# A change to a kernel

A Trainium2 kernel in raw Bass. Each change is traced through the code before it is run; then its result is given, and at the end why.

## The inputs

From the reference program:

~~~python
D_MODEL = 2048
BATCH = 1
SEQ = 512
DEPTH = 1
DEC_BATCH = 8
DEC_SEQ = 4
PAST_LEN = 2048
PAGE_SIZE = 128
HEAD_DIM = 128
NSA_HEADS = D_MODEL // (2 * HEAD_DIM)
NSA_KV_HEADS = 2
NSA_GROUP = NSA_HEADS // NSA_KV_HEADS
NSA_WIDTH = NSA_HEADS * HEAD_DIM
NSA_BLOCK = 64
NSA_TOP_N = 16
NSA_WINDOW = 512
GDN_HEADS = D_MODEL // (2 * HEAD_DIM)
GDN_WIDTH = GDN_HEADS * HEAD_DIM
GDN_CONV = 4
GDN_CHUNK = 64
MIX_WIDTH = NSA_WIDTH + GDN_WIDTH
D_FF = (11 * D_MODEL) // 4
FFN_CONV = 3
KV_COLS = NSA_KV_HEADS * 2 * HEAD_DIM
IN_COLS = NSA_WIDTH + 3 * KV_COLS + 3 * NSA_HEADS + 4 * GDN_WIDTH + 2 * GDN_HEADS
DN_ALPHA = (2 * DEPTH) ** 0.25
DN_BETA = (8 * DEPTH) ** -0.25
LN_EPS = 1e-5
NORM_EPS = 1e-6
NEG = -1e30
FORCE = 1e4
SLC_QBLOCK = 64
WIN_QBLOCK = 128
kernel_name = 'hybrid_nsa_gdn_decoder_step'
F32 = jnp.float32
~~~

The reference program's inputs, by name, type and shape:

~~~text
x_prompt: float32 [1, 512, 2048]
x_sample: float32 [8, 4, 2048]
cache_cmp_kv: float32 [1, 160, 128, 2, 2, 128]
cache_slc_kv: float32 [1, 160, 128, 2, 2, 128]
cache_win_kv: float32 [1, 8, 512, 2, 2, 128]
state_gdn: float32 [1, 8, 8, 128, 128]
state_gdn_conv: float32 [1, 8, 3, 3072]
state_ffn_conv: float32 [1, 8, 2, 5632]
page_table: int32 [8, 16]
w_in: float32 [1, 2048, 6696]
w_o: float32 [1, 2048, 2048]
cmp_pe: float32 [1, 64, 2, 128]
cmp_w1: float32 [1, 2, 8192, 128]
cmp_w2: float32 [1, 2, 128, 128]
gdn_conv_w: float32 [1, 4, 3072]
gdn_a_log: float32 [1, 8]
gdn_dt_bias: float32 [1, 8]
gdn_norm_g: float32 [1, 128]
ln1_g: float32 [1, 2048]
ln1_b: float32 [1, 2048]
ffn_w_up: float32 [1, 2048, 11264]
ffn_conv_w: float32 [1, 3, 5632]
ffn_w_down: float32 [1, 5632, 2048]
ln2_g: float32 [1, 2048]
ln2_b: float32 [1, 2048]
~~~

## The kernel

This version passes the check below. Parts that the changes do not touch are left out, as marked.

~~~python
import numpy as np
import concourse.bass as bass
# ... lines 3 to 8 stand in the diff
AX = mybir.AxisListType.X
P = 128
DM = 2048
SEQ = 512
# ... lines 13 to 18 stand in the diff
HD = 128
H, KVH = 8, 2
GRP = H // KVH
# ... lines 22 to 26 left out
KT = DM // P
FF = 11 * DM // 4
FT = FF // P
QT = SEQ // P
KVC = KVH * 2 * HD
# ... lines 32 to 35 left out
O_AB = O_Z + GH * HD
G_FIRST = O_GATE // 512
G_ALL = (O_AB - 3 * H) // 512
ALPHA = 2.0 ** 0.25
# ... lines 40 to 84 left out
class Count:
    def __init__(self, eng, sem, base=0):
        self.eng, self.sem, self.base, self.n = eng, sem, base, 0
    def link(self, ins):
# ... lines 89 to 94 stand in the diff
        held = []
        def sem(name):
            held.append(nc.alloc_semaphore(name=name))
            return held[-1]
# ... lines 99 to 102 left out
        def sb(ctx, name, shape, dt=F32):
            return ctx.enter_context(nc.sbuf_tensor(name, shape, dt))
        def banks(ctx, name):
            return [ctx.enter_context(nc.psum_tensor(f"{name}{i}", [P, 512], F32)) for i in range(8)]
# ... lines 107 to 110 left out
        CS = sb(top, "consts", [P, C_N])
        GAB = sb(top, "gab", [P, QT + 1, 40])
        def cst(name, rows=P):
# ... lines 114 to 119 stand in the diff
        c_sem = sem("consts_in")
        with ExitStack() as ph:
            xn = sb(ph, "x_nat", [P, QT + 1, DM])
            ps = banks(ph, "a")
            x_in, tr, ev_v, ev_a = (sem(n) for n in ("x_in", "x_tr", "x_ev_v", "x_ev_a"))
            block = ph.enter_context(nc.Block())
            @block.sync
            def _(sp):
                sp.dma_start(CS[:, :], C_dram[:, 0:C_N]).then_inc(c_sem, 16)
                sp.dma_start(xn[:, 0:QT, :], A["x_prompt"][0].rearrange("(t p) d -> p t d", p=P)).then_inc(x_in, 16)
                sp.dma_start(xn[0:NS, QT, :], A["x_sample"].rearrange("b t d -> (b t) d")).then_inc(x_in, 16)
                sp.wait_ge(ev_v, 10)
                sp.wait_ge(ev_a, 10)
            @block.tensor
            def _(pe):
                pe.wait_ge(c_sem, 16)
                pe.wait_ge(x_in, 32)
                for u in range(20):
                    tt, kg = u // 4, u % 4
                    n = P if tt < QT else NS
                    if u >= 8:
                        pe.wait_ge(ev_v if u % 2 == 0 else ev_a, (u - 8) // 2 + 1)
# ... lines 142 to 154 left out
            def _(dve):
                evac(dve, nc.vector.tensor_copy, 0, ev_v)
            @block.scalar
            def _(act):
                evac(act, nc.scalar.copy, 1, ev_a)
# ... lines 160 to 171 stand in the diff
            block = ph.enter_context(nc.Block())
            @block.sync
            def _(sp):
                for n in range(4):
                    sp.dma_start(W[:, n], W_in[:, :, n * P:(n + 1) * P]).then_inc(w_in[n], 16)
                sp.dma_start(S_xt.rearrange("k p n -> p k n"), XT[:]).then_inc(gs, 16)
                sp.dma_start(WG[:, :, 0:24], W_in[:, :, O_GATE:O_QKV]).then_inc(wg, 16)
                sp.dma_start(WG[:, :, 24:40], W_in[:, :, O_AB:O_AB + 16]).then_inc(wg, 16)
                sp.dma_start(par[:, 0, :], A["gdn_a_log"].partition_broadcast(P)[:, 0, :]).then_inc(small, 16)
                sp.dma_start(par[:, 1, :], A["gdn_dt_bias"].partition_broadcast(P)[:, 0, :]).then_inc(small, 16)
# ... lines 182 to 202 stand in the diff
                    n = P if tt < QT else NS
                    for k in range(KT):
                        last = nc.tensor.matmul(ps[4 if tt < QT else 5][0:n, (tt % QT) * 40:(tt % QT) * 40 + 40], XT[:, k, tt * P:tt * P + n], WG[:, k],
                                                start=k == 0, stop=k == KT - 1)
# ... lines 207 to 221 stand in the diff
                    act.wait_ge(st_out[n], 16 * G_ALL + 16)
                ch = Count(act, ach)
# ... lines 224 to 230 left out
                nc.scalar.activation(GAB[:, 0:QT, 0:24], GAB[:, 0:QT, 0:24], ACT.Sigmoid)
                nc.scalar.activation(GAB[0:NS, QT, 0:24], GAB[0:NS, QT, 0:24], ACT.Sigmoid).then_inc(smd, 1)
# ... lines 233 to 240 stand in the diff
                for rows, tiles in ((P, range(QT)), (NS, [QT])):
                    a, b = tiles[0], tiles[-1] + 1
# ... lines 243 to 248 left out
                for rows, tiles in ((P, range(QT)), (NS, [QT])):
# ... lines 250 to 253 left out
                    ch.link(nc.vector.scalar_tensor_tensor(GAB[0:rows, a:b, 24:32], v[:, :, 0:8], -1.0, ea, ALU.mult, ALU.mult))
        main.close()
# ... lines 256 to 267 stand in the diff
                sp.wait_ge(ev_v, 8)
                sp.wait_ge(ev_a, 7)
                for i in range(3):
                    cols = slice(i * KVC, (i + 1) * KVC)
                    sp.dma_start(O[2 + i][0, 0].rearrange("(t p) g c d -> p t (g c d)", p=P), NAT[:, 0:QT, cols]).then_inc(out, 16)
                    if i < 2:
                        sp.dma_start(O[8 + i][0].rearrange("b t g c d -> (b t) (g c d)"), NAT[0:NS, QT, cols]).then_inc(out, 16)
                    else:
                        for b in range(B):
                            sp.dma_start(O[10][0, b, WIN - T:WIN].rearrange("t g c d -> t (g c d)"),
                                         NAT[b * T:(b + 1) * T, QT, cols]).then_inc(out, 16)
                sp.wait_ge(out, 16 * (2 * B + 5))
            @block.tensor
            def _(pe):
                pe.wait_ge(kv_in, 16)
                for u in range(15):
                    tt, i = u // 3, u % 3
                    n = P if tt < QT else NS
                    if u >= 8:
                        pe.wait_ge(ev_v if u % 2 == 0 else ev_a, (u - 8) // 2 + 1)
# ... lines 288 to 293 stand in the diff
                    n = P if tt < QT else NS
                    eng.wait_ge(tr, u + 1)
                    copy(NAT[0:n, tt, i * KVC:(i + 1) * KVC], ps[u % 8][0:n, :]).then_inc(s, 1)
            @block.vector
            def _(dve):
                evac(dve, nc.vector.tensor_copy, 0, ev_v)
# ... lines 300 to 305 stand in the diff
        top.enter_context(att)
        CK = sb(att, "ck", [P, B, NB, KVH])
        CV = sb(att, "cv", [NB, B, KVH, HD])
# ... lines 309 to 311 left out
        with ExitStack() as ph:
# ... lines 313 to 321 left out
            xn_in = [sem(f"xn_in{i}") for i in range(RG)]
            w_in4, pn_in, tr, ev_a, ev_v, acc, peb, hid, ckv, out4, pt_in = (sem("c_" + n) for n in (
# ... lines 324 to 329 left out
            def _(sp):
                sp.dma_start(PT[:, :], A["page_table"].rearrange("(o b) n -> o (b n)", o=1)).then_inc(pt_in, 16)
                sp.dma_start(XN[:, 0:NX - 1], O[2][0, 0].rearrange("(q t) g c d -> t q (g c d)", t=PAGE)).then_inc(pn_in, 16)
                for n in range(2):
                    for g in range(KVH):
                        sp.dma_start(XN[n * BLK:(n + 1) * BLK, NX - 1, g * 2 * HD:(g + 1) * 2 * HD],
                                     A["cmp_pe"][0].rearrange("t c d -> t (c d)")).then_inc(pn_in, 16)
                for c in range(2):
                    sp.dma_start(W1[:, c], A["cmp_w1"][0, c].rearrange("(t d) e -> d t e", d=HD)).then_inc(w_in4, 16)
                sp.dma_start(W2[:], A["cmp_w2"][0].rearrange("c e d -> e c d")).then_inc(w_in4, 16)
# ... lines 340 to 438 left out
        with ExitStack() as ph:
            lo, hi = AT["dist"][0], AT["slope"][1]
# ... lines 441 to 465 left out
            def _(sp):
                sp.dma_start(CP[:, :], C_dram[:, lo:hi]).then_inc(kv_in, 16)
                for i in range(2):
                    for g in range(KVH):
                        r = R_KV + KVC * (i + 1) + g * 2 * HD
                        sp.dma_start(K[:, i, g], S_proj[r:r + P, 0:SEQ]).then_inc(kv_in, 16)
                        sp.dma_start(V[:, :, i, g, :], O[3 + i][0, 0, :, g, 1].rearrange("(t p) d -> p t d", p=P)).then_inc(kv_in, 16)
                sp.dma_start(Q[:, :], S_proj[0:P, 0:SEQ]).then_inc(q_in, 16)
                with sp.Fori(1, H) as h:
                    sp.wait_ge(s_ready, h * NJ)
                    sp.dma_start(Q[:, :], S_proj[bass.ds(h * P, P), 0:SEQ]).then_inc(q_in, 16)
                sp.wait_ge(o_out, 2 + H * QT)
# ... lines 478 to 547 left out
            def _(dve):
# ... lines 549 to 560 left out
                with dve.Fori(0, H) as h:
# ... lines 562 to 565 left out
                    for j in range(NJ + 1):
                        if j < NJ:
# ... lines 568 to 573 left out
                            ins = nc.vector.scalar_tensor_tensor(s, ps[j % 3][:, 0:w], SCALE, bias, ALU.mult, ALU.add)
# ... lines 575 to 583 left out
        with ExitStack() as ph:
            lo, hi = AT["ali_s"][0], AT["same_q"][1]
# ... lines 586 to 656 left out
            def _(gp):
                nc.gpsimd.memset(GR[:], 0.0).then_inc(gz, 1)
                nc.gpsimd.memset(QS[:], 0.0).then_inc(gz, 1)
# ... lines 660 to 770 left out
            def _(dve):
# ... lines 772 to 778 left out
                def chunk(G, c):
                    dve.wait_ge(s_task, G * NT + UN * (c + 1) + 4)
                    dst = SW[:, 0:WIN] if c == 4 else SC[:, c * 512:(c + 1) * 512]
                    bias = cp("ali_w", 0, WIN) if c == 4 else cp("ali_s", c * 512, (c + 1) * 512)
                    nc.vector.scalar_tensor_tensor(dst, ps[2 + c % 2][:, :], SCALE, bias, ALU.mult, ALU.add).then_inc(s_free, 1)
# ... lines 784 to 844 left out
        CW = 3 * GH * HD
        NL = 7
        QC = QT
        with ExitStack() as ph:
            lo, hi = AT["upto"][0], AT["s_batch"][1]
# ... lines 850 to 855 left out
            RAW = sb(ph, "conv_rows", [3 * B + 4, CW])
            CB = sb(ph, "conv_cols", [P, 3, GH, 3 * B + 4])
            E = sb(ph, "ext", [P, 3, SEQ + 3])
            ES = sb(ph, "ext_s", [P, 3, B, T + 3])
            CT = sb(ph, "conv_out", [P, 3, TOK])
            TAIL = sb(ph, "conv_tail", [P, 3, 3 + 3 * B])
            TO = sb(ph, "conv_tail_rows", [3 + 3 * B, 3, HD])
# ... lines 863 to 896 left out
            SN = sb(ph, "states_new", [P, B, HD])
# ... lines 898 to 910 left out
            def col(tile, rows, h, off=0, tiles=slice(0, QT)):
# ... lines 912 to 914 left out
            def _(sp):
# ... lines 916 to 919 left out
                with sp.Fori(0, GH) as h:
# ... lines 921 to 925 left out
                    cols = bass.ds(h * HD, HD)
# ... lines 927 to 935 left out
            def _(gp):
                nc.gpsimd.memset(E[:, :, 0:3], 0.0).then_inc(s7("zero"), 1)
                gp.wait_ge(s7("c_in"), 64)
                def load(h):
                    for i in range(3):
                        q = QKV[:, i, bass.ds(h, 1)]
                        gp.dma_start(E[:, i, 3:], q[:, :, 0:SEQ].rearrange("p o n -> p (o n)")).then_inc(s7("e_in"), 16)
                        gp.dma_start(ES[:, i, :, 3:], q[:, :, SEQ:].rearrange("p o (b t) -> p (o b) t", t=T)).then_inc(s7("e_in"), 16)
# ... lines 944 to 1132 left out
            def _(dve):
                dve.sem_inc(s7("fin"), 1)
# ... lines 1135 to 1151 left out
                with dve.Fori(0, GH) as h:
# ... lines 1153 to 1156 left out
                    for j in range(4):
                        for i in range(3):
                            w = CB[:, i, h1, 3 * B + j]
                            o, x = CT[:, i, 0:SEQ], E[:, i, j:j + SEQ]
                            os_, xs = CT[:, i, SEQ:].rearrange("p (b t) -> p b t", t=T), ES[:, i, :, j:j + T]
# ... lines 1162 to 1170 left out
                    nc.vector.tensor_copy(TAIL[:, :, 3:].rearrange("p i (b j) -> p i b j", j=3), ES[:, :, :, T:T + 3]).then_inc(s7("conv"), 1)
# ... lines 1172 to 1221 left out
                    for l in range(1, NL):
# ... lines 1223 to 1227 left out
                        if l < NL - 1:
                            nc.vector.tensor_tensor(ttf, ttf, ps[3][:, :], ALU.subtract)
                            nc.vector.tensor_tensor(tif, tif, ps[2][:, :], ALU.subtract).then_inc(s7("inv"), 1)
                        else:
                            nc.vector.tensor_tensor(ttf, ttf, ps[3][:, :], ALU.subtract).then_inc(s7("inv_end"), 1)
# ... lines 1233 to 1249 left out
                    for k in range(2):
                        half = SN[:, 4 * k:4 * k + 4].rearrange("p b v -> p (b v)")
# ... lines 1252 to 1264 left out
                    out = MIX[:, bass.ds(h + H, 1)]
                    nc.vector.scalar_tensor_tensor(out[:, :, 0:SEQ].rearrange("p o n -> p (o n)"), ps[0][:, :], NG_[:, 0:1], ZT[:, 0:SEQ], ALU.mult, ALU.mult)
# ... lines 1267 to 1273 stand in the diff
                MU = sb(ph, tag + "_mu", [P, TOK])
                RS = sb(ph, tag + "_rs", [P, TOK])
                GB = sb(ph, tag + "_gb", [P, 2, KT])
# ... lines 1277 to 1282 stand in the diff
                    with nc.allow_non_contiguous_dma("small columns"):
# ... lines 1284 to 1289 stand in the diff
                        nc.tensor.matmul(ps[0][:, :], cst("ones"), X[:, k, 0:SEQ], start=k == 0, stop=k == KT - 1)
                        last = nc.tensor.matmul(ps[1][:, 0:NS], cst("ones"), X[:, k, SEQ:], start=k == 0, stop=k == KT - 1)
                    last.then_inc(su, 1)
                    for k in range(KT):
                        pe.wait_ge(sq, k + 1)
                        nc.tensor.matmul(ps[2][:, :], cst("ones"), SQ[:, k % NQ, 0:SEQ], start=k == 0, stop=k == KT - 1)
                        nc.tensor.matmul(ps[3][:, 0:NS], cst("ones"), SQ[:, k % NQ, SEQ:], start=k == 0, stop=k == KT - 1).then_inc(vs, 1)
                @block.vector
                def _(dve):
# ... lines 1299 to 1302 left out
                    for k in range(KT):
                        nc.vector.tensor_tensor(X[:, k], X[:, k], MU[:], ALU.subtract).then_inc(ce, 1)
                    dve.wait_ge(vs, KT)
                    nc.vector.tensor_scalar(RS[:, 0:SEQ], ps[2][:, :], 1.0 / DM, 1e-5, ALU.mult, ALU.add)
                    c.link(nc.vector.tensor_scalar(RS[:, SEQ:], ps[3][:, 0:NS], 1.0 / DM, 1e-5, ALU.mult, ALU.add))
                    nc.vector.reciprocal(RS[:], RS[:]).then_inc(va, 1)
# ... lines 1309 to 1314 stand in the diff
                        act.wait_ge(ce, k + 1)
                        if k >= NQ:
                            act.wait_ge(vs, k - NQ + 1)
                        nc.scalar.activation(SQ[:, k % NQ], X[:, k], ACT.Square).then_inc(sq, 1)
                    act.wait_ge(va, 1)
                    nc.scalar.activation(RS[:], RS[:], ACT.Sqrt).then_inc(rs, 1)
                    act.wait_ge(gb_in, 32)
# ... lines 1322 to 1431 stand in the diff
                    for k in range(4):
                        last = nc.tensor.transpose(ps[6 + q % 2][0:2 + SR, k * P:(k + 1) * P], TL[:, q * 4 + k], ident)
# ... lines 1434 to 1470 stand in the diff
                            else:
# ... lines 1472 to 1528 stand in the diff
            tr, ev_v, ev_a, out = (sem("y_" + n) for n in ("tr", "ev_v", "ev_a", "out"))
            block = ph.enter_context(nc.Block())
            @block.sync
            def _(sp):
                for t in range(QT + 1):
                    sp.wait_ge(ev_v, 2 * t + 2)
                    sp.wait_ge(ev_a, 2 * t + 2)
                    if t < QT:
                        sp.dma_start(O[0][0, t * P:(t + 1) * P, :], YN[:, t]).then_inc(out, 16)
                    else:
                        sp.dma_start(O[1].rearrange("b t d -> (b t) d"), YN[0:NS, t]).then_inc(out, 16)
                sp.wait_ge(out, 16 * (QT + 1))
            @block.tensor
            def _(pe):
                for u in range(20):
                    tt, kg = u // 4, u % 4
                    n = P if tt < QT else NS
                    if u >= 8:
                        pe.wait_ge(ev_v if u % 2 == 0 else ev_a, (u - 8) // 2 + 1)
                    for k in range(4):
                        last = nc.tensor.transpose(ps[u % 8][0:n, k * P:(k + 1) * P], HT[:, kg * 4 + k, tt * P:tt * P + n], ident)
                    last.then_inc(tr, 1)
            def rows_evac(eng, copy, par, s):
                for u in range(par, 20, 2):
# ... lines 1553 to 1555 left out
                    copy(YN[0:n, tt, kg * 512:(kg + 1) * 512], ps[u % 8][0:n, :]).then_inc(s, 1)
            @block.vector
            def _(dve):
                rows_evac(dve, nc.vector.tensor_copy, 0, ev_v)
            @block.scalar
            def _(act):
                rows_evac(act, nc.scalar.copy, 1, ev_a)
# ... lines 1563 to 1585 left out
~~~

## The check

Each version is built for the chip and then run in the instruction-level simulator with its race detector on. The run must end, and the outputs must be finite and agree with the reference within bounds. A version can fail by a data race, a semaphore race, a deadlock, NaN or inf, wrong values, a read of memory that it has not written, or a refusal by the build. The simulator fills memory that was never written with NaN and refuses most reads of bytes that still belong to an earlier tile.

## Change 1, to the kernel above

~~~diff
--- before.py
+++ after.py
@@ -3,6 +3,7 @@
 from concourse import mybir
 from contextlib import ExitStack
 F32 = mybir.dt.float32
+F32R = mybir.dt.float32r
 I32 = mybir.dt.int32
 ACT = mybir.ActivationFunctionType
 ALU = mybir.AluOpType
@@ -13,6 +14,8 @@
 B, T = 8, 4
 NS = B * T
 TOK = SEQ + NS
+HT2 = TOK // 2
+SP2 = SEQ - HT2
 PAST, PAGE = 2048, 128
 NPG = PAST // PAGE
 NPOOL = B * NPG * 5 // 4
@@ -89,6 +92,12 @@
         self.n += 1
         ins.then_inc(self.sem, 1)
         self.eng.wait_ge(self.sem, self.base + self.n)
+def product(nc, banks2, wh, wl, xh, xl, start, stop):
+    for i, (w, x) in enumerate(((wh, xh), (wh, xl), (wl, xh))):
+        for half in range(2):
+            last = nc.tensor.matmul(banks2[half][:, 0:HT2], w, x[:, half * HT2:(half + 1) * HT2],
+                                    start=start and i == 0, stop=stop and i == 2)
+    return last
 def build(nc, A, O, C_dram, AT):
     top = ExitStack()
     with top:
@@ -114,6 +123,8 @@
             a, b = AT[name]
             return CS[0:rows, a:b]
         ident = cst("ident")
+        SR = 2 * B
+        FB = sb(top, "ffn_cols", [P, FT, SR + 3])
         main = ExitStack()
         top.enter_context(main)
         XT = sb(main, "xt", [P, KT, TOK])
@@ -160,12 +171,17 @@
         W_in = A["w_in"][0].rearrange("(k p) n -> p k n", p=P)
         with ExitStack() as ph:
             W = sb(ph, "w_ring", [P, 4, KT, P])
+            WH = sb(ph, "w_hi", [P, 2, KT, P], F32R)
+            WL = sb(ph, "w_lo", [P, 2, KT, P], F32R)
+            XH = sb(ph, "x_hi", [P, KT, TOK], F32R)
+            XL = sb(ph, "x_lo", [P, KT, TOK], F32R)
             WG = sb(ph, "w_small", [P, KT, 40])
             ST = sb(ph, "stage", [P, 4, TOK])
             tmp = sb(ph, "g_tmp", [P, QT + 1, 16])
             par = sb(ph, "g_par", [P, 2, GH])
             ps = banks(ph, "b")
             w_in = [sem(f"w_in{i}") for i in range(4)]
+            wh, wl, xh, xl = (sem(n) for n in ("w_hi_r", "w_lo_r", "x_hi_r", "x_lo_r"))
             st_out = [sem(f"st_out{i}") for i in range(4)]
             acc, ev, wg, sm, smd, small, gs = (sem(n) for n in ("acc", "acc_ev", "wg_in", "sm_ps", "sm_done", "par_in", "gs_out"))
             dch, ach, sx = (sem(n) for n in ("ch2_v", "ch2_a", "sm_exp"))
@@ -182,21 +198,22 @@
                 for lo, hi, off in ((1, G_FIRST, 0), (G_FIRST, G_ALL, 24)):
                     with sp.Fori(lo, hi) as g:
                         for n in range(4):
-                            sp.wait_ge(acc, g * 4 + n - 3)
+                            sp.wait_ge(wl, g * 4 + n - 3)
                             sp.dma_start(W[:, n], W_in[:, :, bass.ds(g * 512 + (n * P + off), P)]).then_inc(w_in[n], 16)
                 sp.wait_ge(smd, 1)
                 sp.dma_start(S_gate[:, :], GAB[0:NS, QT, 0:24]).then_inc(gs, 16)
                 sp.wait_ge(gs, 32)
             @block.tensor
             def _(pe):
+                pe.sem_inc(acc, 2)
+                pe.wait_ge(xl, 1)
                 with pe.Fori(0, G_ALL) as g:
                     for n in range(4):
-                        pe.wait_ge(w_in[n], g * 16 + 16)
+                        pe.wait_ge(wl, g * 4 + n + 1)
                         pe.wait_ge(ev, g * 4 + n + 1)
-                        a, b = ps[2 * (n % 2)], ps[2 * (n % 2) + 1]
                         for k in range(KT):
-                            nc.tensor.matmul(a[:, :], W[:, n, k], XT[:, k, 0:SEQ], start=k == 0, stop=k == KT - 1)
-                            last = nc.tensor.matmul(b[:, 0:NS], W[:, n, k], XT[:, k, SEQ:TOK], start=k == 0, stop=k == KT - 1)
+                            last = product(nc, ps[2 * (n % 2):2 * (n % 2) + 2], WH[:, n % 2, k], WL[:, n % 2, k], XH[:, k], XL[:, k],
+                                           k == 0, k == KT - 1)
                         last.then_inc(acc, 1)
                 pe.wait_ge(wg, 32)
                 for tt in range(QT + 1):
@@ -207,15 +224,16 @@
                 last.then_inc(sm, 1)
             @block.scalar
             def _(act):
+                nc.scalar.copy(XH[:, 0:KT // 2], XT[:, 0:KT // 2]).then_inc(xh, 1)
                 act.sem_inc(ev, 2)
                 for n in range(4):
                     act.sem_inc(st_out[n], 16)
                 with act.Fori(0, G_ALL) as g:
                     for n in range(4):
-                        act.wait_ge(acc, g * 4 + n + 1)
+                        act.wait_ge(acc, g * 4 + n + 3)
                         act.wait_ge(st_out[n], g * 16 + 16)
-                        nc.scalar.copy(ST[:, n, 0:SEQ], ps[2 * (n % 2)][:, :])
-                        nc.scalar.copy(ST[:, n, SEQ:TOK], ps[2 * (n % 2) + 1][:, 0:NS]).then_inc(ev, 1)
+                        nc.scalar.copy(ST[:, n, 0:HT2], ps[2 * (n % 2)][:, 0:HT2])
+                        nc.scalar.copy(ST[:, n, HT2:TOK], ps[2 * (n % 2) + 1][:, 0:HT2]).then_inc(ev, 1)
                         act.wait_ge(ev, g * 4 + n + 3)
                         act.dma_start(S_proj[bass.ds(g * 512 + n * P, P), :], ST[:, n]).then_inc(st_out[n], 16)
                 for n in range(4):
@@ -233,8 +251,22 @@
                 nc.scalar.activation(GAB[:, 0:QT, 32:40], GAB[:, 0:QT, 32:40], ACT.Sigmoid)
                 nc.scalar.activation(GAB[0:NS, QT, 32:40], GAB[0:NS, QT, 32:40], ACT.Sigmoid).then_inc(smd, 1)
                 act.wait_ge(smd, 2)
+            @block.gpsimd
+            def _(gp):
+                with gp.Fori(0, G_ALL) as g:
+                    for n in range(4):
+                        gp.wait_ge(wh, g * 4 + n + 1)
+                        nc.gpsimd.tensor_tensor(WL[:, n % 2], W[:, n], WH[:, n % 2].bitcast(F32), ALU.subtract).then_inc(wl, 1)
             @block.vector
             def _(dve):
+                nc.vector.tensor_copy(XH[:, KT // 2:], XT[:, KT // 2:]).then_inc(xh, 1)
+                dve.wait_ge(xh, 2)
+                nc.vector.tensor_tensor(XL[:], XT[:], XH[:].bitcast(F32), ALU.subtract).then_inc(xl, 1)
+                with dve.Fori(0, G_ALL) as g:
+                    for n in range(4):
+                        dve.wait_ge(w_in[n], g * 16 + 16)
+                        dve.wait_ge(acc, g * 4 + n + 1)
+                        nc.vector.tensor_copy(WH[:, n % 2], W[:, n]).then_inc(wh, 1)
                 dve.wait_ge(sm, 1)
                 dve.wait_ge(small, 32)
                 ch = Count(dve, dch)
@@ -256,12 +288,18 @@
         with ExitStack() as ph:
             KV = sb(ph, "kv_t", [P, 12, TOK])
             NAT = sb(ph, "kv_nat", [P, QT + 1, 3 * KVC])
+            RAW3 = sb(ph, "ffn_rows", [SR + 3, FF])
             ps = banks(ph, "c")
             kv_in, tr, ev_v, ev_a, out = (sem(n) for n in ("kv_in", "kv_tr", "kv_ev_v", "kv_ev_a", "kv_out"))
+            raw_in, fb_ps, fb_a = (sem(n) for n in ("raw3_in", "fb_ps", "fb_a"))
+            NF3, RF = 8, SR + 3
+            FBS = [(q * FT // NF3, (q + 1) * FT // NF3) for q in range(NF3)]
             block = ph.enter_context(nc.Block())
             @block.sync
             def _(sp):
                 sp.dma_start(KV[:], S_proj[R_KV:R_KV + 1536].rearrange("(k p) n -> p k n", p=P)).then_inc(kv_in, 16)
+                sp.dma_start(RAW3[0:SR], A["state_ffn_conv"][0].rearrange("b r c -> (b r) c")).then_inc(raw_in, 16)
+                sp.dma_start(RAW3[SR:RF], A["ffn_conv_w"][0]).then_inc(raw_in, 16)
                 for b in range(B):
                     sp.dma_start(O[10][0, b, 0:WIN - T].rearrange("t g c d -> t (g c d)"),
                                  A["cache_win_kv"][0, b, T:WIN].rearrange("t g c d -> t (g c d)")).then_inc(out, 16)
@@ -288,6 +326,13 @@
                     for k in range(4):
                         last = nc.tensor.transpose(ps[u % 8][0:n, k * P:(k + 1) * P], KV[:, i * 4 + k, tt * P:tt * P + n], ident)
                     last.then_inc(tr, 1)
+                pe.wait_ge(raw_in, 32)
+                pe.wait_ge(ev_v, 8)
+                pe.wait_ge(ev_a, 7)
+                for q, (lo, hi) in enumerate(FBS):
+                    for k in range(lo, hi):
+                        last = nc.tensor.transpose(ps[q][:, (k - lo) * RF:(k - lo + 1) * RF], RAW3[:, k * P:(k + 1) * P], ident[0:RF, 0:RF])
+                    last.then_inc(fb_ps, 1)
             def evac(eng, copy, par, s):
                 for u in range(par, 15, 2):
                     tt, i = u // 3, u % 3
@@ -300,6 +345,9 @@
             @block.scalar
             def _(act):
                 evac(act, nc.scalar.copy, 1, ev_a)
+                for q, (lo, hi) in enumerate(FBS):
+                    act.wait_ge(fb_ps, q + 1)
+                    nc.scalar.copy(FB[:, lo:hi].rearrange("p f n -> p (f n)"), ps[q][:, 0:(hi - lo) * RF]).then_inc(fb_a, 1)
         NPB = SEQ // BLK
         MIX = sb(top, "mix", [P, 2 * GH, TOK])
         att = ExitStack()
@@ -1267,7 +1315,7 @@
                     nc.vector.scalar_tensor_tensor(out[:, :, SEQ:].rearrange("p o n -> p (o n)"), ps[4][:, 0:NS], NG_[:, 0:1], ZT[:, SEQ:], ALU.mult, ALU.mult).then_inc(s7("fin"), 1)
                     nc.vector.memset(PAD7[:, :], 0.0).then_inc(s7("levels"), 1)
                     assert ch.n == LINKS, ch.n
-        def layer_norm(tag, X, OUT, g_name, b_name):
+        def layer_norm(tag, X, OUT, g_name, b_name, split):
             with ExitStack() as ph:
                 NQ = 4
                 SQ = sb(ph, tag + "_sq", [P, NQ, TOK])
@@ -1277,6 +1325,7 @@
                 ps = banks(ph, tag)
                 gb_in, su, ce, sq, vs, va, rs, sc, fin, ch = (sem(f"{tag}_{n}") for n in (
                     "gb_in", "sum", "centred", "squared", "sq_sum", "var", "rstd", "scaled", "fin", "ch"))
+                hi, lo_s, al = (sem(f"{tag}_{n}") for n in ("hi", "lo", "alpha"))
                 block = ph.enter_context(nc.Block())
                 @block.sync
                 def _(sp):
@@ -1284,6 +1333,12 @@
                         for i, name in enumerate((g_name, b_name)):
                             sp.dma_start(GB[:, i, :], A[name][0].rearrange("(k p) -> p k", p=P)).then_inc(gb_in, 16)
                     sp.wait_ge(fin, KT)
+                if split:
+                    @block.gpsimd
+                    def _(gp):
+                        for k in range(KT):
+                            gp.wait_ge(hi, k + 1)
+                            nc.gpsimd.tensor_tensor(XL[:, k], OUT[:, k], XH[:, k].bitcast(F32), ALU.subtract).then_inc(lo_s, 1)
                 @block.tensor
                 def _(pe):
                     for k in range(KT):
@@ -1309,6 +1364,10 @@
                     dve.wait_ge(rs, 1)
                     for k in range(KT):
                         nc.vector.tensor_tensor(X[:, k], X[:, k], RS[:], ALU.mult).then_inc(sc, 1)
+                    if split:
+                        for k in range(KT):
+                            dve.wait_ge(lo_s, k + 1)
+                            nc.vector.tensor_scalar(OUT[:, k], OUT[:, k], ALPHA, None, ALU.mult).then_inc(al, 1)
                 @block.scalar
                 def _(act):
                     for k in range(KT):
@@ -1322,110 +1381,155 @@
                     for k in range(KT):
                         act.wait_ge(sc, k + 1)
                         nc.scalar.activation(OUT[:, k], X[:, k], ACT.Identity, scale=GB[:, 0, k:k + 1], bias=GB[:, 1, k:k + 1]).then_inc(fin, 1)
+                        if split:
+                            act.wait_ge(fin, k + 1)
+                            nc.scalar.copy(XH[:, k], OUT[:, k]).then_inc(hi, 1)
+        XH = sb(top, "m_hi", [P, KT, TOK], F32R)
+        XL = sb(top, "m_lo", [P, KT, TOK], F32R)
         res = ExitStack()
         top.enter_context(res)
         XR = sb(res, "x_res", [P, KT, TOK])
         with ExitStack() as ph:
-            W = sb(ph, "wo_ring", [P, 4, KT, P])
+            W = sb(ph, "wo_ring", [P, 2, KT, P])
+            WH = sb(ph, "wo_hi", [P, 2, KT, P], F32R)
+            WL = sb(ph, "wo_lo", [P, 2, KT, P], F32R)
             ps = banks(ph, "h")
-            w_in = [sem(f"wo_in{i}") for i in range(4)]
-            x_in, acc, ev = sem("xr_in"), sem("o_acc"), sem("o_ev")
+            w_in = [sem(f"wo_in{i}") for i in range(2)]
+            x_in, acc, ev, wh, wl, xh, xl = (sem("o_" + n) for n in ("xr_in", "acc", "ev", "wh", "wl", "xh", "xl"))
             W_o = A["w_o"][0].rearrange("(k p) n -> p k n", p=P)
             block = ph.enter_context(nc.Block())
-            NGO = DM // 512
+            NGO = DM // 256
             @block.sync
             def _(sp):
-                for n in range(4):
+                for n in range(2):
                     sp.dma_start(W[:, n], W_o[:, :, n * P:(n + 1) * P]).then_inc(w_in[n], 16)
                 sp.dma_start(XR[:], S_xt.rearrange("k p n -> p k n")).then_inc(x_in, 16)
                 with sp.Fori(1, NGO) as g:
-                    for n in range(4):
-                        sp.wait_ge(acc, g * 4 + n - 3)
-                        sp.dma_start(W[:, n], W_o[:, :, bass.ds(g * 512 + n * P, P)]).then_inc(w_in[n], 16)
-                sp.wait_ge(ev, NGO * 4 + 2)
+                    for n in range(2):
+                        sp.wait_ge(wl, g * 2 + n - 1)
+                        sp.dma_start(W[:, n], W_o[:, :, bass.ds(g * 256 + n * P, P)]).then_inc(w_in[n], 16)
+                sp.wait_ge(ev, NGO * 2 + 2)
             @block.tensor
             def _(pe):
+                pe.sem_inc(acc, 2)
+                pe.wait_ge(xl, 1)
                 with pe.Fori(0, NGO) as g:
-                    for n in range(4):
-                        pe.wait_ge(w_in[n], g * 16 + 16)
-                        pe.wait_ge(ev, g * 4 + n + 1)
-                        a, b = ps[2 * (n % 2)], ps[2 * (n % 2) + 1]
+                    for n in range(2):
+                        pe.wait_ge(wl, g * 2 + n + 1)
+                        pe.wait_ge(ev, g * 2 + n + 1)
                         for k in range(KT):
-                            nc.tensor.matmul(a[:, :], W[:, n, k], MIX[:, k, 0:SEQ], start=k == 0, stop=k == KT - 1)
-                            last = nc.tensor.matmul(b[:, 0:NS], W[:, n, k], MIX[:, k, SEQ:TOK], start=k == 0, stop=k == KT - 1)
+                            last = product(nc, ps[2 * n:2 * n + 2], WH[:, n, k], WL[:, n, k], XH[:, k], XL[:, k], k == 0, k == KT - 1)
                         last.then_inc(acc, 1)
+            @block.scalar
+            def _(act):
+                nc.scalar.copy(XH[:], MIX[:]).then_inc(xh, 1)
+                with act.Fori(0, NGO) as g:
+                    for n in range(2):
+                        act.wait_ge(w_in[n], g * 16 + 16)
+                        act.wait_ge(acc, g * 2 + n + 1)
+                        nc.scalar.copy(WH[:, n], W[:, n]).then_inc(wh, 1)
+            @block.gpsimd
+            def _(gp):
+                with gp.Fori(0, NGO) as g:
+                    for n in range(2):
+                        gp.wait_ge(wh, g * 2 + n + 1)
+                        nc.gpsimd.tensor_tensor(WL[:, n], W[:, n], WH[:, n].bitcast(F32), ALU.subtract).then_inc(wl, 1)
             @block.vector
             def _(dve):
                 dve.sem_inc(ev, 2)
+                dve.wait_ge(xh, 1)
+                nc.vector.tensor_tensor(XL[:], MIX[:], XH[:].bitcast(F32), ALU.subtract).then_inc(xl, 1)
                 dve.wait_ge(x_in, 16)
                 with dve.Fori(0, NGO) as g:
-                    for n in range(4):
-                        dve.wait_ge(acc, g * 4 + n + 1)
-                        x = XR[:, bass.ds(g * 4 + n, 1)].rearrange("p o n -> p (o n)")
-                        nc.vector.scalar_tensor_tensor(x[:, 0:SEQ], x[:, 0:SEQ], ALPHA, ps[2 * (n % 2)][:, :], ALU.mult, ALU.add)
-                        nc.vector.scalar_tensor_tensor(x[:, SEQ:], x[:, SEQ:], ALPHA, ps[2 * (n % 2) + 1][:, 0:NS], ALU.mult, ALU.add).then_inc(ev, 1)
-        layer_norm("ln1", XR, MIX, "ln1_g", "ln1_b")
+                    for n in range(2):
+                        dve.wait_ge(acc, g * 2 + n + 3)
+                        x = XR[:, bass.ds(g * 2 + n, 1)].rearrange("p o n -> p (o n)")
+                        for half in range(2):
+                            c = slice(half * HT2, (half + 1) * HT2)
+                            last = nc.vector.scalar_tensor_tensor(x[:, c], x[:, c], ALPHA, ps[2 * n + half][:, 0:HT2], ALU.mult, ALU.add)
+                        last.then_inc(ev, 1)
+        layer_norm("ln1", XR, MIX, "ln1_g", "ln1_b", True)
         res.close()
         HT = MIX
-        ffn = ExitStack()
-        top.enter_context(ffn)
-        AC = sb(ffn, "act_t", [P, FT, TOK])
-        NF = FT // 4
-        SR = 2 * B
         with ExitStack() as ph:
-            W = sb(ph, "up_ring", [P, 4, KT, P])
-            FB = sb(ph, "ffn_cols", [P, FT, SR + 3])
+            NF = 4
+            NCH = FT // NF
+            NTASK, NUSE = 12, 12
+            FREED = {0: 1, 1: 3, 10: 5, 11: 7}
+            W = sb(ph, "f_ring", [P, 4, KT * P])
+            WH = sb(ph, "f_hi", [P, 2, KT * P], F32R)
+            WL = sb(ph, "f_lo", [P, 2, KT * P], F32R)
+            AH = sb(ph, "act_hi", [P, NF, TOK], F32R)
+            AL = sb(ph, "act_lo", [P, NF, TOK], F32R)
+            AF = sb(ph, "act_f", [P, 2, TOK])
             UE = sb(ph, "u_ext", [P, 2, SEQ + 2])
             US = sb(ph, "u_ext_s", [P, 2, B, T + 2])
             UC = sb(ph, "u_conv", [P, 2, TOK])
             TL = sb(ph, "u_tail", [P, FT, 2 + SR])
-            RAW = AC[0:SR + 3].rearrange("p f n -> p (f n)")[:, 0:FF]
-            TO = W[0:2 + SR].rearrange("p s k c -> p (s k c)")[:, 0:FF]
+            TO = W[0:2 + SR].rearrange("p s c -> p (s c)")[:, 0:FF]
             ps = banks(ph, "i")
             w_in = [sem(f"up_in{i}") for i in range(4)]
-            raw_in, fb_ps, fb, acc, ue, cv, ge, uv, z9, tl, tev, tout, ch = (sem("f_" + n) for n in (
-                "raw_in", "fb_ps", "fb", "acc", "ue", "conv", "gelu", "prod", "zero", "tail_ps", "tail_ev", "tail_out", "ch"))
+            wh, wl, used, acc, ue, cv, ge, af, ah, al, z9, rd, tl, tev, tout, ch = (sem("f_" + n) for n in (
+                "wh", "wl", "used", "acc", "ue", "conv", "gelu", "prod", "ah", "al", "zero", "read", "tail_ps", "tail_ev", "tail_out", "ch"))
             W_up = A["ffn_w_up"][0].rearrange("(k p) n -> p k n", p=P)
+            W_dn = A["ffn_w_down"][0].rearrange("(k p) n -> p k n", p=P)
             block = ph.enter_context(nc.Block())
             NTR = FT // 4
+            def up_tile(t, s):
+                return t[:, s].rearrange("p (k c) -> p k c", c=P)
+            def down_tile(t, s):
+                return t[:, s].rearrange("p (k c) -> p k c", c=512)
             @block.sync
             def _(sp):
-                sp.dma_start(RAW[0:SR], A["state_ffn_conv"][0].rearrange("b r c -> (b r) c")).then_inc(raw_in, 16)
-                sp.dma_start(RAW[SR:SR + 3], A["ffn_conv_w"][0]).then_inc(raw_in, 16)
-                for s in range(4):
-                    c = (s % 2) * FF + (s // 2) * P
-                    sp.dma_start(W[:, s], W_up[:, :, c:c + P]).then_inc(w_in[s], 16)
-                with sp.Fori(1, FT // 2) as i:
-                    for s in range(4):
-                        sp.wait_ge(acc, i * 4 + s - 3)
-                        sp.dma_start(W[:, s], W_up[:, :, bass.ds(i * 256 + ((s % 2) * FF + (s // 2) * P), P)]).then_inc(w_in[s], 16)
+                def load(c, s):
+                    if s < 8:
+                        off = (s % 2) * FF + (s // 2) * P
+                        return sp.dma_start(up_tile(W, s % 4), W_up[:, :, bass.ds(c * 512 + off, P)]).then_inc(w_in[s % 4], 16)
+                    return sp.dma_start(down_tile(W, s % 4), W_dn[:, bass.ds(c * NF, NF), (s - 8) * 512:(s - 7) * 512]).then_inc(w_in[s % 4], 16)
+                with sp.Fori(0, NCH) as c:
+                    for s in range(NTASK):
+                        sp.wait_ge(wl, c * NTASK + s + 1)
+                        load(c, s)
                 sp.wait_ge(tev, NTR)
                 sp.dma_start(O[7][0, 0], TO[0:2]).then_inc(tout, 16)
                 sp.dma_start(O[13][0].rearrange("b r c -> (b r) c"), TO[2:2 + SR]).then_inc(tout, 16)
                 sp.wait_ge(tout, 32)
+            @block.gpsimd
+            def _(gp):
+                gp.sem_inc(wl, 4)
+                with gp.Fori(0, NCH) as c:
+                    for s in range(NTASK):
+                        gp.wait_ge(wh, c * NTASK + s + 1)
+                        nc.gpsimd.tensor_tensor(WL[:, s % 2], W[:, s % 4], WH[:, s % 2].bitcast(F32), ALU.subtract).then_inc(wl, 1)
             @block.tensor
             def _(pe):
-                pe.wait_ge(raw_in, 32)
-                n = SR + 3
-                for q in range(NTR):
-                    if q >= 2:
-                        pe.wait_ge(fb, q - 1)
-                    for k in range(4):
-                        j = q * 4 + k
-                        last = nc.tensor.transpose(ps[6 + q % 2][:, k * n:(k + 1) * n], RAW[:, j * P:(j + 1) * P], ident[0:n, 0:n])
-                    last.then_inc(fb_ps, 1)
-                with pe.Fori(0, FT // 2) as i:
-                    for n in range(2):
-                        pe.wait_ge(uv, i * 2 + n + 1)
+                pe.sem_inc(acc, 3)
+                with pe.Fori(0, NCH) as c:
+                    for n in range(NF):
+                        pe.wait_ge(rd, c * NUSE + n + 1)
                         for v in range(2):
                             s = 2 * n + v
-                            pe.wait_ge(w_in[s], i * 16 + 16)
-                            a, b = ps[3 * n + v], ps[3 * n + 2]
+                            pe.wait_ge(wl, c * NTASK + s + 5)
+                            b = 4 * (n % 2) + 2 * v
                             for k in range(KT):
-                                nc.tensor.matmul(a[:, :], W[:, s, k], HT[:, k, 0:SEQ], start=k == 0, stop=k == KT - 1)
-                                last = nc.tensor.matmul(b[:, v * NS:(v + 1) * NS], W[:, s, k], HT[:, k, SEQ:TOK], start=k == 0, stop=k == KT - 1)
-                            last.then_inc(acc, 1)
-                pe.wait_ge(uv, FT + 2)
+                                last = product(nc, ps[b:b + 2], up_tile(WH, s % 2)[:, k], up_tile(WL, s % 2)[:, k], XH[:, k], XL[:, k],
+                                               k == 0, k == KT - 1)
+                            last.then_inc(used, 1)
+                    for p in range(8):
+                        s = 8 + p // 2
+                        pe.wait_ge(rd, c * NUSE + NF + p + 1)
+                        if p % 2 == 0:
+                            pe.wait_ge(wl, c * NTASK + s + 5)
+                        for k in range(NF):
+                            if p == 0:
+                                pe.wait_ge(al, c * NF + k + 1)
+                            for j in range(2):
+                                col = (p % 2) * 256 + j * P
+                                b = 4 * (p % 2) + 2 * j
+                                last = product(nc, ps[b:b + 2], down_tile(WH, s % 2)[:, k, col:col + P], down_tile(WL, s % 2)[:, k, col:col + P],
+                                               AH[:, k], AL[:, k], k == 0, k == NF - 1)
+                        last.then_inc(acc, 1)
+                pe.wait_ge(rd, NCH * NUSE + 2)
                 for q in range(NTR):
                     if q >= 2:
                         pe.wait_ge(tev, q - 1)
@@ -1434,37 +1538,54 @@
                     last.then_inc(tl, 1)
             @block.scalar
             def _(act):
-                with act.Fori(0, FT // 2) as i:
-                    for n in range(2):
-                        act.wait_ge(acc, i * 4 + 2 * n + 2)
-                        act.wait_ge(cv, i * 2 + n + 1)
-                        nc.scalar.copy(UE[:, n, 2:], ps[3 * n][:, :])
-                        nc.scalar.copy(US[:, n, :, 2:], ps[3 * n + 2][:, 0:NS].rearrange("p (b t) -> p b t", t=T)).then_inc(ue, 1)
-                        act.wait_ge(cv, i * 2 + n + 3)
-                        nc.scalar.activation(UC[:, n], UC[:, n], ACT.Gelu_apprx_tanh).then_inc(ge, 1)
+                def high(c, s):
+                    act.wait_ge(w_in[s % 4], c * 48 + (s // 4) * 16 + 16)
+                    if s in FREED:
+                        act.wait_ge(acc, c * 8 + FREED[s])
+                    else:
+                        act.wait_ge(used, c * 8 + s - 1)
+                    nc.scalar.copy(WH[:, s % 2], W[:, s % 4]).then_inc(wh, 1)
+                def chunk(c):
+                    high(c, 0)
+                    high(c, 1)
+                    for n in range(NF):
+                        high(c, 2 * n + 2)
+                        high(c, 2 * n + 3)
+                        b = 4 * (n % 2)
+                        act.wait_ge(used, c * 8 + 2 * n + 2)
+                        act.wait_ge(cv, c * NF + n + 1)
+                        nc.scalar.copy(UE[:, n % 2, 2:2 + HT2], ps[b][:, 0:HT2])
+                        nc.scalar.copy(UE[:, n % 2, 2 + HT2:], ps[b + 1][:, 0:SP2])
+                        nc.scalar.copy(US[:, n % 2, :, 2:], ps[b + 1][:, SP2:HT2].rearrange("p (b t) -> p b t", t=T)).then_inc(ue, 1)
+                        act.wait_ge(cv, c * NF + n + 3)
+                        nc.scalar.activation(UC[:, n % 2], UC[:, n % 2], ACT.Gelu_apprx_tanh).then_inc(ge, 1)
+                        act.wait_ge(af, c * NF + n + 1)
+                        nc.scalar.copy(AH[:, n], AF[:, n % 2]).then_inc(ah, 1)
+                    for s in range(10, NTASK):
+                        high(c, s)
+                with act.Fori(0, NCH) as c:
+                    chunk(c)
                 for q in range(NTR):
                     act.wait_ge(tl, q + 1)
                     nc.scalar.copy(TO[:, q * 512:(q + 1) * 512], ps[6 + q % 2][0:2 + SR, :]).then_inc(tev, 1)
             @block.vector
             def _(dve):
-                dve.sem_inc(uv, 2)
+                dve.sem_inc(rd, 2)
                 dve.sem_inc(cv, 2)
-                n = SR + 3
-                nc.vector.memset(UE[:, :, 0:2], 0.0)
-                for q in range(NTR):
-                    dve.wait_ge(fb_ps, q + 1)
-                    nc.vector.tensor_copy(FB[:].rearrange("p f n -> p (f n)")[:, q * 4 * n:(q + 1) * 4 * n], ps[6 + q % 2][:, 0:4 * n]).then_inc(fb, 1)
-                dve.wait_ge(fb, NTR)
-                with dve.Fori(0, FT // 2) as i:
-                    c = Count(dve, ch, i * 6)
-                    for n in range(2):
-                        j1 = bass.ds(i * 2 + n, 1)
-                        dve.wait_ge(ue, i * 2 + n + 1)
-                        c.link(nc.vector.tensor_copy(US[:, n, :, 0:2], FB[:, j1, 0:SR].rearrange("p o (b j) -> p (o b) j", j=2)))
+                nc.vector.memset(UE[:, :, 0:2], 0.0).then_inc(z9, 1)
+                dve.wait_ge(z9, 1)
+                with dve.Fori(0, NCH) as c:
+                    lk = Count(dve, ch, c * 16)
+                    for n in range(NF):
+                        m = n % 2
+                        b = 4 * m
+                        j1 = bass.ds(c * NF + n, 1)
+                        dve.wait_ge(ue, c * NF + n + 1)
+                        lk.link(nc.vector.tensor_copy(US[:, m, :, 0:2], FB[:, j1, 0:SR].rearrange("p o (b j) -> p (o b) j", j=2)))
                         for j in range(3):
                             w = FB[:, j1, SR + j]
-                            o, x = UC[:, n, 0:SEQ], UE[:, n, j:j + SEQ]
-                            os_, xs = UC[:, n, SEQ:].rearrange("p (b t) -> p b t", t=T), US[:, n, :, j:j + T]
+                            o, x = UC[:, m, 0:SEQ], UE[:, m, j:j + SEQ]
+                            os_, xs = UC[:, m, SEQ:].rearrange("p (b t) -> p b t", t=T), US[:, m, :, j:j + T]
                             if j == 0:
                                 nc.vector.tensor_scalar(o, x, w, None, ALU.mult)
                                 last = nc.vector.tensor_scalar(os_, xs, w, None, ALU.mult)
@@ -1472,57 +1593,26 @@
                                 nc.vector.scalar_tensor_tensor(o, x, w, o, ALU.mult, ALU.add)
                                 last = nc.vector.scalar_tensor_tensor(os_, xs, w, os_, ALU.mult, ALU.add)
                             if j < 2:
-                                c.link(last)
-                        nc.vector.tensor_copy(TL[:, j1, 0:2].rearrange("p o r -> p (o r)"), UE[:, n, SEQ:SEQ + 2])
-                        nc.vector.tensor_copy(TL[:, j1, 2:].rearrange("p o (b j) -> p (o b) j", j=2), US[:, n, :, T:T + 2]).then_inc(cv, 1)
-                        dve.wait_ge(ge, i * 2 + n + 1)
-                        out = AC[:, j1].rearrange("p o n -> p (o n)")
-                        nc.vector.tensor_tensor(out[:, 0:SEQ], UC[:, n, 0:SEQ], ps[3 * n + 1][:, :], ALU.mult)
-                        nc.vector.tensor_tensor(out[:, SEQ:], UC[:, n, SEQ:], ps[3 * n + 2][:, NS:2 * NS], ALU.mult).then_inc(uv, 1)
-        with ExitStack() as ph:
-            CH = 4
-            KC = FT // CH
-            W = sb(ph, "down_ring", [P, 8, KC, P])
-            ps = banks(ph, "j")
-            w_in = [sem(f"dn_in{i}") for i in range(8)]
-            used, acc, ev = sem("d_used"), sem("d_acc"), sem("d_ev")
-            W_dn = A["ffn_w_down"][0].rearrange("(k p) n -> p k n", p=P)
-            block = ph.enter_context(nc.Block())
-            NGD = DM // 256
-            @block.sync
-            def _(sp):
-                for s in range(8):
-                    sp.dma_start(W[:, s], W_dn[:, (s % CH) * KC:(s % CH + 1) * KC, (s // CH) * P:(s // CH + 1) * P]).then_inc(w_in[s], 16)
-                with sp.Fori(1, NGD) as i:
-                    for s in range(8):
-                        sp.wait_ge(used, i * 8 + s - 7)
-                        sp.dma_start(W[:, s], W_dn[:, (s % CH) * KC:(s % CH + 1) * KC, bass.ds(i * 256 + (s // CH) * P, P)]).then_inc(w_in[s], 16)
-                sp.wait_ge(ev, NGD * 2 + 2)
-            @block.tensor
-            def _(pe):
-                with pe.Fori(0, NGD) as i:
-                    for n in range(2):
-                        pe.wait_ge(ev, i * 2 + n + 1)
-                        a, b = ps[2 * n], ps[2 * n + 1]
-                        for c in range(CH):
-                            s = n * CH + c
-                            pe.wait_ge(w_in[s], i * 16 + 16)
-                            for k in range(KC):
-                                f = c * KC + k
-                                nc.tensor.matmul(a[:, :], W[:, s, k], AC[:, f, 0:SEQ], start=f == 0, stop=f == FT - 1)
-                                last = nc.tensor.matmul(b[:, 0:NS], W[:, s, k], AC[:, f, SEQ:TOK], start=f == 0, stop=f == FT - 1)
-                            last.then_inc(used, 1)
-            @block.vector
-            def _(dve):
-                dve.sem_inc(ev, 2)
-                with dve.Fori(0, NGD) as i:
-                    for n in range(2):
-                        dve.wait_ge(used, i * 8 + 4 * n + 4)
-                        x = HT[:, bass.ds(i * 2 + n, 1)].rearrange("p o n -> p (o n)")
-                        nc.vector.scalar_tensor_tensor(x[:, 0:SEQ], x[:, 0:SEQ], ALPHA, ps[2 * n][:, :], ALU.mult, ALU.add)
-                        nc.vector.scalar_tensor_tensor(x[:, SEQ:], x[:, SEQ:], ALPHA, ps[2 * n + 1][:, 0:NS], ALU.mult, ALU.add).then_inc(ev, 1)
-        ffn.close()
-        layer_norm("ln2", HT, HT, "ln2_g", "ln2_b")
+                                lk.link(last)
+                        nc.vector.tensor_copy(TL[:, j1, 0:2].rearrange("p o r -> p (o r)"), UE[:, m, SEQ:SEQ + 2])
+                        nc.vector.tensor_copy(TL[:, j1, 2:].rearrange("p o (b j) -> p (o b) j", j=2), US[:, m, :, T:T + 2]).then_inc(cv, 1)
+                        dve.wait_ge(ge, c * NF + n + 1)
+                        for half in range(2):
+                            cols = slice(half * HT2, (half + 1) * HT2)
+                            last = nc.vector.tensor_tensor(AF[:, m, cols], UC[:, m, cols], ps[b + 2 + half][:, 0:HT2], ALU.mult)
+                        last.then_inc(af, 1)
+                        dve.wait_ge(ah, c * NF + n + 1)
+                        lk.link(nc.vector.tensor_tensor(AL[:, n], AF[:, m], AH[:, n].bitcast(F32), ALU.subtract))
+                        dve.sem_inc(rd, 1)
+                        dve.sem_inc(al, 1)
+                    for p in range(8):
+                        dve.wait_ge(acc, c * 8 + p + 4)
+                        for j in range(2):
+                            for half in range(2):
+                                x = HT[:, 2 * p + j, half * HT2:(half + 1) * HT2]
+                                last = nc.vector.tensor_tensor(x, x, ps[4 * (p % 2) + 2 * j + half][:, 0:HT2], ALU.add)
+                        last.then_inc(rd, 1)
+        layer_norm("ln2", HT, HT, "ln2_g", "ln2_b", False)
         with ExitStack() as ph:
             YN = sb(ph, "y_rows", [P, QT + 1, DM])
             ps = banks(ph, "k")
~~~

### Trace

1. Hunks in order.
- Constants F32R, HT2 = 544/2 = 272, SP2 = 512-272 = 240, and a helper `product` (three matmuls per half, two banks).
- `FB` [P,44,19] moves to `top`.
- Projection: new `WH`, `WL`, `XH`, `XL`; semaphores `wh`, `wl`, `xh`, `xl`; `acc` seeded with 2.
- KV phase: `RAW3` is loaded, transposed and copied into `FB`.
- `layer_norm`: `split` with `hi`, `lo_s`, `al`.
- Output projection: a 2-slot ring with hi/lo parts.
- FFN: up and down fused into 11 chunks of 4 f-tiles, 12 weight tasks per chunk. The separate down phase is removed.

2. `product` writes `banks2[half][:, 0:272]`, 1088 bytes, inside one 2 KiB bank. Start is set only for k=0, i=0, once per half, and the halves are different banks. Could a second start clear another open group? Each bank holds one group at a time, so no bits are lost. hi·hi + hi·lo + lo·hi drops only lo·lo, a small term.

3. Projection, task u = 4g+n. DVE waits `acc >= u+1`; with the seed 2 that means u-1 tasks are done, so task u-2, the last user of slot u%2, is finished. u=0 and u=1 pass on the seed; u=2 needs task 0. GpSimd writes `WL` after `wh >= u+1`, which inherits that wait. PE waits `wl >= u+1`. SP refills `W[:, n]` after `wl >= u-3`, so task u-4 has been read by DVE and GpSimd. ACT waits `acc >= u+3`, u+1 tasks done. PE's `ev >= u+1` with seed 2 gives evacuation of u-2, matching banks `2*(n%2)`. The copies 0:272 and 272:544 fill `ST`. The ring closes.

4. `xh` is raised by ACT and DVE, and its only wait is for 2, which needs both. `XL` follows it, and PE waits `xl`. GpSimd touches only SBUF operands, so its PSUM ban is not met.

5. KV phase: 15 evacuations are 8 even and 7 odd, and PE waits for both counts before reusing banks. FBS bounds are 0,5,11,16,22,27,33,38,44; at most 6*19 = 114 columns. Input [19,128] with ident [19,19] gives [128,19]. `raw_in >= 32` covers both loads. `FB` is read only in the FFN. Nobody waits on `fb_a`; is the last ACT copy ordered? Several Block ends lie between, and ACT itself runs much later waited work on a strict FIFO queue (the Trainium skill's PSUM page), which FFN's DVE observes through `ue`. That closes it.

6. Output projection, u = 2g+n, 8 groups. ACT waits `w_in[n] >= 16g+16` and `acc >= u+1`; GpSimd `wh >= u+1`; SP refill `wl >= u-1`, covering task u-2. PE's `ev >= u+1` gives evacuation of u-2, and DVE's `acc >= u+3` gives task u. The end wait 8*2+2 = 18 is the full count. MIX is fully split before PE starts (`xl`).

7. ln1 with split: ACT writes `OUT[:, k]`, waits `fin`, then copies to `XH[:, k]`. GpSimd subtracts after `hi`. DVE scales `OUT` by ALPHA only after `lo_s >= k+1`, so neither reader is overtaken. SP waits only `fin`, and `al` has no waiter. Could FFN read HT or XL early? HT's next user is DVE itself, far down its queue behind linked instructions. XL's completion was seen by DVE (`lo_s >= 16`) before it leaves the block, and GpSimd leaves its own block too. PE relies on the Block boundary, and its first `wl` wait comes from later GpSimd work.

8. FFN ring, task u = 12c+s, slot s%4. SP waits `wl >= u+1` with seed 4, so task u-4 is done. `w_in` per slot rises three times per chunk: `48c+(s//4)*16+16` is right for s=0 (16), s=4 (32), s=11 (48). `WH` slot reuse: s=2..9 wait `used >= 8c+s-1`, task s-2 done. s=10 needs task 8, p=0,1: acc = 3+8c+2 = 8c+5, as FREED says. s=11: 8c+7. Next s=0: 3+8(c-1)+6 = 8c+1; s=1: 8c+3. At c=0 the seed 3 meets 1 and 3. All agree.

9. `rd`: seed 2, 12 units per chunk. Unit v needs `rd >= v+1`, so v-2 is evacuated; n and p alternate bank sets, 4 units then 8. `rd` mixes `sem_inc` and `then_inc` on DVE. Can the `sem_inc` of n=0 overtake p=7's completion? It follows a link wait on a later DVE instruction, and the DVE queue is strict FIFO, so the order holds. ACT's reads of banks b and b+1 are covered by `ue` before DVE raises `rd`.

10. Deadlock question. ACT runs high(0), high(1), then high(2n+2), high(2n+3), then the evacuation of n. high(8), high(9) need `used` 7 and 8, which PE reaches without unit 3's evacuation. p=0 needs `al` of all four and `rd >= 12c+5`; ACT has produced AH[3] before it reaches high(10). p=1 needs rd 12c+6, after n=3. p=4 needs s=10, freed by p=1; p=6 needs s=11, freed by p=3. Chunk c+1 needs p=5, then p=7. No cycle appears at c=0, a middle c, or c=10.

11. AH reuse: AH[:,0] of chunk c+1 follows high(c+1,1), whose acc is p=7 of chunk c. AF slot reuse follows `ah`. UC is overwritten at n+2, after `ge` and DVE's own product. `cv` seed 2: v+1 frees UE, v+3 means conv v done. Links per chunk: 4 per n (US copy, j=0, j=1, AL) times 4 = 16 = base step.

12. Shapes: UE 2:274 takes 272, the rest 240; US takes 240:272, 32 columns. Down columns `(s-8)*512+(p%2)*256+j*128 = 256p+128j` match HT tile 2p+j. The residual is ALPHA*h once, then eleven additions. Tail: PE waits rd 11*12+2 = 134, the whole count. TO needs 5632 of the 8192 floats in W, all consumed by then.

13. FFN space in bytes: MIX 34816, XH+XL 69632, W 32768, WH+WL 32768, AH+AL 17408, AF 4352, UE 4112, US 384, UC 4352, TL 3168 = 203760. With GAB 800 and FB 3344: 207904. The limit is about 212992, per the Trainium skill's SBUF page. That leaves 5088 bytes for CS, 1272 columns. C_N is in unprinted lines; the per-phase constants are loaded apart, and `ident` and `ones` take 256 columns. No overflow follows from the printed lines. The wo phase is smaller: 192560 plus CS.

14. Operands: each F32R tile is written as F32R by ACT, DVE or GpSimd before matmul reads it, and `bitcast(F32)` is used only for the subtraction. No printed rule refuses it.

15. No fault survives. The riskiest new access is the reuse of AH/WH across chunks, closed by `FREED` with `acc` seeded at 3. What remains open is the narrow space margin and the unwaited `al`/`fb_a`. The forecast is a pass.

Verdict before the run: it passes the check (chance of passing: 77 in 100).

### Result

The version passed the check.

## Why change 1 passed

A near version deadlocked:

~~~text
DeadlockException: Deadlock detected!
simulate(): machine quiescent with 11 timeline(s) still parked — deadlock:
  Core 0: PE waits for PL, PL waits for ACT, ACT waits for PE.
  The program has branches, so an instruction said to be still to come may never run.
  Core 0: PE is stuck at I-8218 (FusedRegOps, just before kernel.py:98): f_wl (Sem195) is 24 and must be >= 25. PL I-5778 (TensorTensor, kernel.py:1503) adds 1 on each pass of its loop, and PL is stuck in that loop at I-5810; 11 more instructions would add to it.
[cut]
~~~

From that version to this one:

~~~diff
--- before.py
+++ after.py
@@ -1551,6 +1551,5 @@
                     for n in range(NF):
                         high(c, 2 * n + 2)
-                        if 2 * n + 3 < 9:
-                            high(c, 2 * n + 3)
+                        high(c, 2 * n + 3)
                         b = 4 * (n % 2)
                         act.wait_ge(used, c * 8 + 2 * n + 2)
~~~

The fragile place is the agreement of four counts over 12 weight tasks per chunk. ACT must raise `wh` once for every `s`, because GpSimd waits `wh >= c*NTASK+s+1` and PE waits `wl >= c*NTASK+s+5`. The unconditional `high(c, 2 * n + 3)` supplies tasks 3, 5, 7 and 9. Besides its weight load (`w_in`), task 9 waits only `used >= 8c+8`, which PE reaches without ACT's evacuation of `n`=3, so no cycle forms.

The near version's `if 2 * n + 3 < 9` drops task 9, so `wh` rises 11 times per chunk. Chunk 0 still gets through: later tasks' increments fill the gap. In chunk 1, after `high(1, 8)`, `wh` is 11+9 = 20, so `f_wl` is 4+20 = 24. PE at `p`=0 (`s`=8) needs 12+8+5 = 25. GpSimd needs `wh` 21. ACT's next raise, `high(1, 10)`, waits `acc >= 8+5 = 13`, which is `p`=1 of the same chunk. That is the message's ring, PE on PL on ACT on PE, with its 24 and 25. The task and chunk are worked out from the code; the message names the engines, the instructions, the semaphore and its values, but not the task or the chunk. The rule, one raise for each counted task, comes from the code.

The trace in hindsight. The forecast was right, by sound reasons. Step 10 decided it: "high(8), high(9) need used 7 and 8, which PE reaches without unit 3's evacuation" is the exact place where the near version breaks, and step 8's task counts support it. The recounts agree: 8c+5 and 8c+7 for `s` 10 and 11, 16 links per chunk, 134 for the tail, 203760 and 207904 bytes. Steps 5 and 7 rest partly on Block boundaries whose behaviour is not printed, and step 13 on the unprinted `C_N`. The result settles the space doubt for the build; for the unwaited `fb_a` and `al` the simulator reported no race, and the chip is not run.

To carry over. When a ring is shared by several engines through running counts, check that every task number is raised exactly once per loop pass by each producer. Carry the counts into the second pass, because a missing raise can be hidden in the first by later tasks' raises.
